# A change to a kernel

A Trainium2 kernel in raw Bass. Each change is traced through the code before it is run; then its result is given, and at the end why.

## The inputs

From the reference program:

~~~python
D_MODEL = 1024
BATCH = 1
SEQ = 512
DEPTH = 2
N_EVEN = (DEPTH + 1) // 2
N_ODD = DEPTH // 2
GDN_HEAD_DIM = 128
GDN_WIDTH = D_MODEL // 2
GDN_HEADS = GDN_WIDTH // GDN_HEAD_DIM
CONV_K = 4
CHUNK = 64
S5_WIDTH = D_MODEL - GDN_WIDTH
S5_GROUP = 16
S5_GROUPS = S5_WIDTH // S5_GROUP
S5_STATE = 64
SB_HEAD_DIM = 128
SB_HEADS = D_MODEL // SB_HEAD_DIM
QBLOCK = 128
FFN_HIDDEN = -(-8 * D_MODEL // (3 * 256)) * 256
EVEN_IN = 4 * GDN_WIDTH + 2 * GDN_HEADS + S5_WIDTH
NORM_EPS = 1e-6
kernel_name = "hybrid_gdn_s5_stickbreak_adaln"
~~~

The reference program's inputs, by name, type and shape:

~~~text
x: float32 [1, 512, 1024]
c: float32 [1, 1024]
ada_w: float32 [2, 1024, 6144]
ada_b: float32 [2, 6144]
norm_mix_w: float32 [2, 1024]
norm_ffn_w: float32 [2, 1024]
ffn_w_in: float32 [2, 1024, 5632]
ffn_w_out: float32 [2, 2816, 1024]
hy_w_in: float32 [1, 1024, 2568]
hy_conv_w: float32 [1, 4, 1536]
hy_a_log: float32 [1, 4]
hy_dt_bias: float32 [1, 4]
hy_head_norm_w: float32 [1, 128]
s5_lam_re: float32 [1, 32, 64]
s5_lam_im: float32 [1, 32, 64]
s5_log_dt: float32 [1, 32]
s5_b_re: float32 [1, 32, 64, 16]
s5_b_im: float32 [1, 32, 64, 16]
s5_c_re: float32 [1, 32, 16, 64]
s5_c_im: float32 [1, 32, 16, 64]
s5_d: float32 [1, 512]
s5_glu_w: float32 [1, 512, 512]
s5_glu_b: float32 [1, 512]
hy_w_out: float32 [1, 1024, 1024]
sb_w_in: float32 [1, 1024, 3072]
sb_w_out: float32 [1, 1024, 1024]
final_norm_w: float32 [1024]
~~~

## The kernel

This version passes the check below. Parts that the changes do not touch are left out, as marked.

~~~python
from contextlib import ExitStack
import numpy as np
import concourse.bass as bass
from concourse import mybir
F32 = mybir.dt.float32
F32R = mybir.dt.float32r
I32 = mybir.dt.int32
ALU = mybir.AluOpType
ACT = mybir.ActivationFunctionType
AX = mybir.AxisListType
P = 128
T = 512
D = 1024
KT = D // P
TT = T // P
# ... lines 16 to 20 left out
G, GH, GP = 32, 16, 64
# ... lines 22 to 24 left out
HALVES = (12, 10)
FT = sum(HALVES)
B_U, B_QKV, B_Z, B_GLU, B_OUT0, B_FF0 = 0, 4, 16, 20, 24, 32
FF_UNITS = 2 * (HALVES[0] + HALVES[1]) + 2 * 16
B_SB = B_FF0 + FF_UNITS
B_OUT1 = B_SB + 24
# ... lines 31 to 42 left out
PI_1 = 6.28125
PI_2 = float(np.float32(0.0019350051879882812))
PI_3 = TWO_PI - PI_1 - PI_2
# ... lines 46 to 51 stand in the diff
          out):
    ctx = ExitStack()
    with ctx:
        base = -(-nc.sbuf_base // 64) * 64
        def at(name, offset, shape, dt=F32):
            return nc.alloc_sbuf_tensor_at(name, shape, dt, offset=base + round(offset * KB))
        h = at("h", 0, [P, KT, T])
        raw = [at(f"raw{s}", 16 + 8 * s, [P, 2048]) for s in range(2)]
        whi = [at(f"whi{s}", 32 + 8 * s, [P, 2048], F32R) for s in range(2)]
        wlo = [at(f"wlo{s}", 48 + 8 * s, [P, 2048], F32R) for s in range(2)]
        hn_hi = at("hn_hi", 64, [P, KT, T], F32R)
        hn_lo = at("hn_lo", 80, [P, KT, T], F32R)
        ff_hi = at("ff_hi", 96, [P, 12, T], F32R)
        ff_lo = at("ff_lo", 120, [P, 12, T], F32R)
        ada1_in = [at(f"ada1_in{s}", 144 + 12 * s, [P, 3072]) for s in range(2)]
        ada1_acc = at("ada1_acc", 168, [P, 3072])
# ... lines 68 to 112 left out
        sb_qk = at("sb_qk", 144, [P, 2, 4, T])
        sb_v = at("sb_v", 160, [P, TT, 4, P])
        zb = [at("zb0", 168, [P, 1280]), at("zb1", 136, [P, 1280])]
        e_b = at("e_b", 173, [P, 1280])
# ... lines 117 to 131 stand in the diff
        S = at("S", 194.5, [P, NH, P])
        sq = small("sq", [P, T])
        sq_sum = small("sq_sum", [P, T])
        diag = small("diag", [P, TT, P])
        vec_a, vec_b = at("vec_a", 202.5, [96, P]), at("vec_b", 203.0, [97, P])
        vb = small("vb", [P, 97])
        ada_bias = small("ada_bias", [P, 96])
        mod = small("mod", [P, 96])
        c_col, c_act = small("c_col", [P, 8]), small("c_act", [P, 8])
        n_scale = small("n_scale", [P, KT])
# ... lines 142 to 155 left out
        EPS_C, ONE_C = cst[:, 0:1], cst[:, 1:2]
        CONV, NMIX, NFFN, NFIN, S5D, GLUB, HNW = 0, 48, 64, 80, 88, 92, 96
        banks = ctx.enter_context(nc.psum_tensor("banks", [P, 8, T], F32))
        bank = [banks[:, i, :] for i in range(8)]
        flat = banks[:, :, :].rearrange("p b t -> p (b t)")
        u_dram = nc.dram_tensor("u_rows_dram", [SC, W, NC], F32, kind="Internal").ap()
        y_dram = nc.dram_tensor("y_rows_dram", [SC, W, NC], F32, kind="Internal").ap()
        def sem(name):
            return ctx.enter_context(nc.semaphore(name))
        raw_in = [sem(f"raw{s}_loaded") for s in range(2)]
        hi_done, lo_done = sem("weights_hi_done"), sem("weights_lo_done")
        block_done, block_free = sem("block_done"), sem("block_free")
# ... lines 168 to 174 left out
        ada1_ld = [sem(f"ada1_loaded{s}") for s in range(2)]
        ada_used, mod_sum, mod_done = sem("ada_tiles_used"), sem("mod_summed"), sem("mod_ready")
        sq_done, sq_added, ss_done = sem("squares_ready"), sem("squares_added"), sem("mean_square_ready")
        sd_done, diag_done, rb_done = sem("norm_root_ready"), sem("norm_diag_ready"), sem("norm_rows_ready")
        h_scaled, hi_norm, hn_done = sem("h_scaled"), sem("hn_hi_done"), sem("hn_done")
# ... lines 180 to 197 left out
        g_done, gc_sum, gc_diff, gates = (sem(n) for n in (
            "g_ready", "g_summed", "g_differences", "gate_factors_ready"))
        conv_tap, conv_done = sem("conv_first_tap"), sem("conv_done")
        silu_done = sem("conv_silu_done")
        gdn_done = sem("gdn_product_done")
        drained = [sem(f"gdn_bank{i}_drained") for i in range(4)]
        qk_sq, qk_root, qn_done, kn_done, kb_done, rv_done = (sem(n) for n in (
            "qk_squares", "qk_root", "q_normed", "k_normed", "k_beta", "v_beta"))
        qd_done, rk_done, kd_done = sem("q_decayed"), sem("rk_ready"), sem("k_decayed")
        dec_exp, dec_done, lt_done, dat_done, x0_done = (sem(n) for n in (
            "decay_exp", "decay_masked", "lt_masked", "dat_ready", "x0_ready"))
        o_done, o_sq_done, o_root, on_done, mo_hi_done, mo_done = (sem(n) for n in (
# ... lines 210 to 223 stand in the diff
        fin_t, fin_copied, out_sem = sem("output_turned"), sem("output_copied"), sem("output_stored")
        def gp(name, hd):
            q = GDN_AT[(name, hd)]
            return q, 4 + q % 4, q // 4 + 1
        def wait_drained(eng, name, hd):
            q = GDN_AT[(name, hd)]
            eng.wait_ge(drained[q % 4], q // 4 + 1)
        def bc(ap, n):
# ... lines 232 to 237 stand in the diff
            def load_slot(n, s, views, first=False):
                if not first:
                    sp.wait_ge(lo_done, n - 1)
                for dst, src in views:
                    sp.dma_start(dst, src).then_inc(raw_in[s], 16)
            def cols(wt, col, k=KT, width=256):
                def views(s):
                    half = k // 2
                    dst = raw[s][:, 0:k * width].rearrange("p (k m) -> p k m", k=k)
                    src = wt[:, bass.ds(col, width)].rearrange("(k p) m -> p k m", p=P)
                    return [(dst[:, 0:half, :], src[:, 0:half, :]), (dst[:, half:k, :], src[:, half:k, :])]
                return views
            def ada0_tile(part, t):
# ... lines 251 to 253 left out
                src = ada_w[0].rearrange("(p t) n -> p t n", t=8)[:, t, part * D:(part + 1) * D]
# ... lines 255 to 295 left out
            sp.wait_ge(y_out, 128)
# ... lines 297 to 303 left out
            with sp.Fori(0, 2) as i:
                for s in range(2):
                    load_slot(12 + 2 * i + s, s, cols(hy_w_out[0], 512 * i + 256 * s)(s))
# ... lines 307 to 313 stand in the diff
                            for two in range(2):
# ... lines 315 to 331 stand in the diff
            with sp.Fori(0, 2) as i:
                for pair in range(2):
                    for kind in range(3):
# ... lines 335 to 341 left out
            for t in range(TT):
                sp.wait_ge(fin_copied, KT)
# ... lines 344 to 347 left out
        def _(pe):
            def pass3(o, lh, ll, rh, rl, first, last):
                pe.matmul(o, lh, rh, start=first, stop=False)
                pe.matmul(o, lh, rl, start=False, stop=False)
                return pe.matmul(o, ll, rh, start=False, stop=last)
            def gemm(unit, b, s, j, rhs_hi, rhs_lo, k_tiles=KT, width=256, pitch=None, units=1):
                mh = whi[s][:, 0:k_tiles * width].rearrange("p (k m) -> p k m", k=k_tiles)
                ml = wlo[s][:, 0:k_tiles * width].rearrange("p (k m) -> p k m", k=k_tiles)
                c0, c1 = j * P, (j + 1) * P
                for k in range(k_tiles):
                    last = pass3(bank[b][:, :], mh[:, k, c0:c1], ml[:, k, c0:c1],
                                 rhs_hi[:, k, :], rhs_lo[:, k, :], k == 0, k == k_tiles - 1)
                last.then_inc(block_done, units)
            def slot_ready(n):
                pe.wait_ge(lo_done, n + 1)
            def four_blocks(slot, unit, rhs_hi, rhs_lo, k_tiles=KT, drained_units=3, first=False):
                for s in range(2):
                    slot_ready(slot + s)
                    for j in range(2):
                        r = 2 * s + j
                        if not first:
                            pe.wait_ge(block_free, unit + r - 3)
                        gemm(unit + r, r, s, j, rhs_hi, rhs_lo, k_tiles)
# ... lines 371 to 379 left out
            def mod_parts(part, accs, n_used):
                pe.wait_ge(ada_used, n_used)
                for n, acc in enumerate(accs):
                    for k in range(KT):
                        m = 8 * (part + n) + k
                        last = pe.matmul(bank[7][:, m:m + 1], acc[:, k * P:(k + 1) * P], ones[:, 0:1],
                                         start=True, stop=True)
                last.then_inc(mod_sum, 1)
# ... lines 388 to 614 left out
            with pe.Fori(0, 2) as i:
                for s in range(2):
                    slot_ready(12 + 2 * i + s)
                    mh = whi[s][:, :].rearrange("p (k m) -> p k m", k=KT)
                    ml = wlo[s][:, :].rearrange("p (k m) -> p k m", k=KT)
                    for j in range(2):
                        r = 2 * s + j
                        pe.wait_ge(block_free, B_OUT0 + 4 * i + r - 3)
                        for k in range(KT):
                            last = pass3(bank[r][:, :], mh[:, k, j * P:(j + 1) * P],
                                         ml[:, k, j * P:(j + 1) * P], mix_hi[k], mix_lo[k],
                                         k == 0, k == KT - 1)
# ... lines 627 to 635 stand in the diff
                            for two in range(2):
                                r = 2 * s + two
                                pe.wait_ge(block_free, unit + 4 * i + r - 3)
# ... lines 639 to 648 stand in the diff
                            slot_ready(slot + 4 * i + s)
# ... lines 650 to 731 stand in the diff
            for k in range(KT):
                pe.wait_ge(h_scaled, 8 * 4 + k + 1)
# ... lines 734 to 740 left out
        def _(act):
            count = [0]
            def step(ins):
                count[0] += 1
                ins.then_inc(act_step, 1)
                act.wait_ge(act_step, count[0])
# ... lines 747 to 810 left out
            def hi(n, s, width=2048, first=False):
                act.wait_ge(raw_in[s], raw_value(n))
                if not first:
                    act.wait_ge(block_done, 2 * (n - 1))
                act.activation(whi[s][:, 0:width], raw[s][:, 0:width], ACT.Copy).then_inc(hi_done, 1)
            def hi_at(n0, i, per, s, width=2048):
                act.wait_ge(raw_in[s], 32 * (n0 // 2 + 1) + 16 * per * i)
                act.wait_ge(block_done, 2 * (n0 - 1) + 2 * per * i)
                act.activation(whi[s][:, 0:width], raw[s][:, 0:width], ACT.Copy).then_inc(hi_done, 1)
# ... lines 820 to 961 left out
            def residual_blocks(unit, slot, n):
                with act.Fori(0, 2) as i:
                    for r in range(4):
                        if r % 2:
                            hi_at(slot + 2 + r // 2, i, 2, r // 2)
                        square(unit + 4 * i + r + 1, n, r, i)
            residual_blocks(B_OUT0, 12, 1)
            norm(1, 24)
            def ffn(layer, slot, unit, n):
                act.preload_act_table(ACT.Silu)
                hidden = FT * layer
                for half, n_f in enumerate(HALVES):
                    with act.Fori(0, n_f // 2) as i:
# ... lines 975 to 981 stand in the diff
                            act.activation(ff_hi[:, 2 * i + s, :], tmp[1][:, :], ACT.Copy)\
                               .then_inc(ff_hi_done, 1)
                    slot, unit, hidden = slot + n_f, unit + 2 * n_f, hidden + n_f
                    final = layer == 1 and half == 1
                    def body(i, last=False):
                        for s in range(4):
                            if not (last and s >= 2):
                                hi_at(slot + 2 + s, i, 4, s % 2, n_f * P if s < 2 else 2048)
                            if half == 1:
                                square(unit + 8 * i + 2 * s + 2, n + 1, s, i)
# ... lines 992 to 994 left out
                    else:
                        with act.Fori(0, 2) as i:
                            body(i)
# ... lines 998 to 1046 stand in the diff
            norm(4, None)
            for k in range(KT):
                act.wait_ge(fin_t, k + 1)
# ... lines 1050 to 1053 left out
        def _(dve):
            count = [0]
            ahead = [None]
            def step(ins):
                count[0] += 1
                ins.then_inc(dve_step, 1)
                dve.wait_ge(dve_step, count[0] if ahead[0] is None else count[0] + ahead[0])
            TTO, TS, STT = dve.tensor_tensor, dve.tensor_scalar, dve.scalar_tensor_tensor
            MUL, ADD, SUB, MAX, MIN = ALU.mult, ALU.add, ALU.subtract, ALU.max, ALU.min
# ... lines 1063 to 1140 left out
            def mod_parts(n, part, parts=2):
                dve.wait_ge(mod_sum, n + 1)
                c_ = slice(8 * part, 8 * (part + parts))
                TTO(mod[:, c_], bank[7][:, c_], ada_bias[:, c_], ADD).then_inc(mod_done, 1)
# ... lines 1145 to 1156 left out
            t0 = bb_t[:, :, :]
# ... lines 1158 to 1162 left out
            TTO(bb_im[:, :, :], bb_im[:, :, :], t0, ADD).then_inc(bb_done, 1)
            mod_parts(0, 0)
            dve.wait_ge(ba_split, 1)
            TTO(w_ba_lo[:, :, :], w_ba[:, :, :], w_ba_hi[:, :, :].bitcast(F32), SUB).then_inc(ba_split, 1)
            def lo(n, s, width=2048):
                dve.wait_ge(hi_done, n + 1)
# ... lines 1169 to 1178 stand in the diff
                    last = TS(diag[:, c_, :], ident[:, :], rstd[:, c_:c_ + 1], None, MUL)
# ... lines 1180 to 1185 stand in the diff
                        if k >= 2:
                            dve.wait_ge(fin_t, k - 1)
                        w_ = vb[:, scale_w + k:scale_w + k + 1]
                    else:
                        if k >= 2:
                            dve.wait_ge(hn_done, 8 * n + k - 1)
                        w_ = n_scale[:, k:k + 1]
                    STT(tmp[k % 2][:, :], h[:, k, :], w_, bank[6], MUL, MUL).then_inc(h_scaled, 1)
                def rest(k):
                    dve.wait_ge(hi_norm, 8 * n + k + 1)
                    STT(hn_lo[:, k, :], tmp[k % 2][:, :], mod[:, shift + k:shift + k + 1],
                        hn_hi[:, k, :].bitcast(F32), ADD, SUB).then_inc(hn_done, 1)
# ... lines 1198 to 1374 left out
            for hd in range(NH):
                q, b, _ = gp("oT", hd)
                dve.wait_ge(gdn_done, q + 1)
                STT(o_z[:, hd, :], bank[b], vb[:, HNW:HNW + 1], z_act[:, hd, :], MUL, MUL).then_inc(oz_done, 1)
            for hd in range(NH):
                dve.wait_ge(mo_hi_done, hd + 1)
                TTO(mo_lo[:, hd, :], o_z[:, hd, :], mo_hi[:, hd, :].bitcast(F32), SUB).then_inc(mo_done, 1)
            def residual(value, b, gate, m, units=1):
# ... lines 1383 to 1393 stand in the diff
            residual_blocks(B_OUT0, 12, 1, 16)
            norm(1, NFFN, 24)
# ... lines 1396 to 1402 stand in the diff
                            dve.wait_ge(gate_act, m + 1)
                            dve.wait_ge(block_free, unit + 4 * i + 2 * s)
                            TTO(tmp[1][:, :], tmp[0][:, :], bank[2 * s + 1], MUL).then_inc(up_mul, 1)
                            lo(slot + 2 + 2 * i + s, s)
# ... lines 1407 to 1428 stand in the diff
                        body(0)
                        body(1, True)
                    else:
# ... lines 1432 to 1469 stand in the diff
        @block.gpsimd
        def _(pool):
            count = [0]
            def step(ins, extra=None):
                count[0] += 1
                ins.then_inc(pool_step, 1)
                pool.wait_ge(pool_step, count[0] if extra is None else count[0] + extra)
            MUL, ADD, SUB = ALU.mult, ALU.add, ALU.subtract
            def select(ap, pattern, start, mult, op=ALU.is_ge, fill=0.0):
                return pool.affine_select(out=ap, in_=ap, compare_op=op, fill=fill, base=start,
                                          pattern=pattern, channel_multiplier=mult)
            pool.memset(EPS_C, EPS)
            pool.memset(ONE_C, 1.0)
# ... lines 1483 to 1493 stand in the diff
                step(select(v, [[-w_, P // w_], [0, w_]], 0, 1))
                step(select(v, [[w_, P // w_], [0, w_]], w_ - 1, -1))
            step(pool.tensor_tensor(level[2][:, :], ones[:, :], level[1][:, :], SUB))
# ... lines 1497 to 1508 left out
            for dst, a_, b_ in ((v_re, c_re, nc_im), (v_im, nc_im, nc_re)):
                d_ = dst[:, :, :, :]
# ... lines 1511 to 1580 left out
            for hd in range(NH):
                pool.wait_ge(dec_exp, hd + 1)
                select(dec[:, hd, :, :], [[0, TT], [1, P]], 0, -1).then_inc(dec_done, 1)
            for hd in range(NH):
                wait_drained(pool, "lt", hd)
                select(LT[:, hd, :, :], [[0, TT], [1, P]], -1, -1).then_inc(lt_done, 1)
                wait_drained(pool, "dT", hd)
# ... lines 1588 to 1612 stand in the diff
        "hy_w_out", "sb_w_in", "sb_w_out", "final_norm_w"]
def kernel(**inputs):
# ... lines 1615 to 1618 left out
    for name in _INS:
        v = np.ascontiguousarray(inputs[name])
        arrays[f"in_{name}_dram"] = v
        args.append(nc.dram_tensor(f"in_{name}_dram", v.shape, mybir.dt.from_np(v.dtype),
                                   kind="ExternalInput").ap())
# ... lines 1624 to 1627 left out
~~~

## The check

Each version is built for the chip and then run in the instruction-level simulator with its race detector on. The run must end, and the outputs must be finite and agree with the reference within bounds. A version can fail by a data race, a semaphore race, a deadlock, NaN or inf, wrong values, a read of memory that it has not written, or a refusal by the build. The simulator fills memory that was never written with NaN and refuses most reads of bytes that still belong to an earlier tile.

## Change 1, to the kernel above

~~~diff
--- before.py
+++ after.py
@@ -46,6 +46,8 @@
 PI_BELOW = float(np.nextafter(np.float32(np.pi), np.float32(0)))
 LN2_1, LN2_2 = 0.693359375, -2.12194440e-4
 ROUND = 12582912.0
+Z_OFF = (0, T, 2 * T, T + 384)
+Z_BANK, Z_COL = tuple(o // T for o in Z_OFF), tuple(o % T for o in Z_OFF)
 def trunk(nc, x, c, ada_w, ada_b, norm_mix_w, norm_ffn_w, ffn_w_in, ffn_w_out, hy_w_in, hy_conv_w,
           hy_a_log, hy_dt_bias, hy_head_norm_w, s5_lam_re, s5_lam_im, s5_log_dt, s5_b_re, s5_b_im,
           s5_c_re, s5_c_im, s5_d, s5_glu_w, s5_glu_b, hy_w_out, sb_w_in, sb_w_out, final_norm_w,
@@ -117,15 +119,15 @@
         sp_hi, sp_lo = at("sp_hi", 178, [P, 1280], F32R), at("sp_lo", 183, [P, 1280], F32R)
         w_b = at("w_b", 112, [P, 1280])
         ones_r, tril_r = at("ones_r", 117, [P, P], F32R), at("tril_r", 117.5, [P, P], F32R)
-        below = at("below", 118, [P, P])
+        ident_r, below_r = at("ident_r", 118, [P, P], F32R), at("below_r", 118.5, [P, P], F32R)
         out_tok = at("out_tok", 96, [P, TT, D])
         cursor = [190.0]
         def small(name, shape, dt=F32):
             t = at(name, cursor[0], shape, dt)
             cursor[0] += -(-int(np.prod(shape[1:])) // 8) * 8 * 4 / KB
             return t
-        ident, ones, triu, strict, tril = (small(n, [P, P])
-                                           for n in ("ident", "ones", "triu", "strict", "tril"))
+        ident, ones, triu, tril, below = (small(n, [P, P])
+                                          for n in ("ident", "ones", "triu", "tril", "below"))
         bd16 = small("bd16", [P, P])
         level = [small(f"level{i}", [P, P]) for i in range(3)]
         tmp = [small(f"tmp{i}", [P, T]) for i in range(2)]
@@ -210,14 +212,13 @@
             "o_done", "o_squares", "o_root", "o_normed", "gdn_half_hi", "gdn_half_ready"))
         gate_act, up_mul, ff_hi_done = (sem(n) for n in (
             "gate_silu", "gate_times_up", "hidden_hi"))
-        qkv_done, sbz, sbz_done, sbe, sb_sp, sb_mask = (sem(n) for n in (
-            "sb_qkv_ready", "sb_scores_done", "sb_scores_copied", "sb_exp", "sb_softplus",
-            "sb_softplus_masked"))
-        sb_spe, sb_hi, sb_lo, sb_c, sb_w, sb_wm, sb_p, sb_o, sbo_hi, sbo_done = (sem(n) for n in (
+        qkv_done, sbz, sbz_done, sbe, sb_sp = (sem(n) for n in (
+            "sb_qkv_ready", "sb_scores_done", "sb_scores_copied", "sb_exp", "sb_softplus"))
+        sb_spe, sb_hi, sb_lo, sb_c, sb_w, sb_p, sb_o, sbo_hi, sbo_done = (sem(n) for n in (
             "sb_log", "sb_softplus_hi", "sb_softplus_split", "sb_sums_done", "sb_exponents",
-            "sb_exponents_masked", "sb_weights", "sb_values_done", "sb_out_hi", "sb_out_ready"))
+            "sb_weights", "sb_values_done", "sb_out_hi", "sb_out_ready"))
         pw0_done = sem("power_zero_set")
-        sb_abs, cons_r, below_done = sem("sb_abs"), sem("rounded_constants"), sem("mask_ready")
+        sb_abs, cons_r = sem("sb_abs"), sem("rounded_constants")
         g_abs, g_ln, beta_done, qk_red, gr_done_, o_red, oz_done, glu_hi = (sem(n) for n in (
             "decay_input_abs", "softplus_log", "beta_ready", "qk_squares_summed", "unused",
             "o_squares_summed", "o_gated", "glu_product_hi"))
@@ -232,6 +233,16 @@
             return ap.unsqueeze(2).to_broadcast([P, ap.shape[1], n])
         def perm(ap):
             return ap.rearrange("p (c j) -> p j c", j=SC)
+        def ada_steps(eng, layer, n_f, body):
+            if layer == 0:
+                body(0, False)
+                with eng.Fori(1, 5) as i:
+                    body(i, True)
+                if n_f > 10:
+                    body(5, False)
+            else:
+                with eng.Fori(0, n_f // 2) as i:
+                    body(i, False)
         block = ctx.enter_context(nc.Block())
         @block.sync
         def _(sp):
@@ -307,7 +318,7 @@
             def ffn(layer, slot):
                 first = 0
                 for half, n_f in enumerate(HALVES):
-                    with sp.Fori(0, n_f // 2) as i:
+                    def in_slots(i):
                         for s in range(2):
                             sp.wait_ge(lo_done, slot + 2 * i + s - 1)
                             dst = raw[s][:, :].rearrange("p (k two m) -> p k two m", k=KT, two=2)
@@ -315,17 +326,14 @@
                                 src = ffn_w_in[layer][:, bass.ds(two * F + (first + s) * P + i * 256, P)]
                                 sp.dma_start(dst[:, :, two, :], src.rearrange("(k p) m -> p k m", p=P))\
                                   .then_inc(raw_in[s], 16)
+                    with sp.Fori(0, n_f // 2) as i:
+                        in_slots(i)
                     slot += n_f
                     rows = ffn_w_out[layer][first * P:(first + n_f) * P, :]
                     with sp.Fori(0, 2) as i:
                         for s in range(4):
                             load_slot(slot + 4 * i + s, s % 2,
                                       cols(rows, 512 * i + 128 * s, k=n_f, width=P)(s % 2))
-                            if layer == 0:
-                                sp.wait_ge(ada_used, 47 + 8 * half + s + 4 * i)
-                                src = ada_w[1].rearrange("(p t) n -> p (t n)", t=8)[
-                                    :, bass.ds(s * 6 * D + half * 3 * D + i * (4 * 6 * D), 3 * D)]
-                                sp.dma_start(ada1_in[s % 2][:, :], src).then_inc(ada1_ld[s % 2], 16)
                     slot += 8
                     first += n_f
             ffn(0, 16)
@@ -627,9 +635,7 @@
                         last.then_inc(block_done, 1)
             norm(1)
             def ffn(layer, slot, unit, n):
-                hidden = FT * layer
                 for half, n_f in enumerate(HALVES):
-                    pe.wait_ge(hn_done, 8 * (n + 1))
                     with pe.Fori(0, n_f // 2) as i:
                         for s in range(2):
                             slot_ready(slot + 2 * i + s)
@@ -639,10 +645,15 @@
                                 mh = whi[s][:, :].rearrange("p (k two m) -> p k two m", k=KT, two=2)
                                 ml = wlo[s][:, :].rearrange("p (k two m) -> p k two m", k=KT, two=2)
                                 for k in range(KT):
+                                    if r == 0:
+                                        pe.wait_ge(hn_done, 8 * n + k + 1)
                                     last = pass3(bank[r][:, :], mh[:, k, two, :], ml[:, k, two, :],
                                                  hn_hi[:, k, :], hn_lo[:, k, :], k == 0, k == KT - 1)
                                 last.then_inc(block_done, 1)
-                    slot, unit, hidden = slot + n_f, unit + 2 * n_f, hidden + n_f
+                    slot, unit = slot + n_f, unit + 2 * n_f
+                    if layer == 0:
+                        mod_parts(6 + 3 * half, [ada1_acc[:, r * D:(r + 1) * D] for r in range(3)],
+                                  56 + 8 * half)
                     pe.wait_ge(block_free, unit)
                     with pe.Fori(0, 2) as i:
                         for s in range(4):
@@ -650,82 +661,108 @@
                             pe.wait_ge(block_free, unit + 8 * i + 2 * s - 3)
                             gemm(0, s, s % 2, 0, ff_hi, ff_lo, n_f, P, units=2)
                     slot, unit = slot + 8, unit + 16
-                    if layer == 0:
-                        mod_parts(6 + 3 * half, [ada1_acc[:, r * D:(r + 1) * D] for r in range(3)],
-                                  56 + 8 * half)
             ffn(0, 16, B_FF0, 1)
             norm(2)
-            off = (0, 512, 1024, 896)
-            z_bank = (0, 1, 2, 1)
-            z_col = (0, 0, 0, 384)
-            pe.wait_ge(hn_done, 24)
             pe.wait_ge(cons_r, 1)
+            def project(p_, m):
+                kind, j = m // 2, m % 2
+                s, unit = (p_ + kind) % 2, B_SB + 6 * p_ + m
+                if j == 0:
+                    slot_ready(54 + 3 * p_ + kind)
+                pe.wait_ge(block_free, unit - 1)
+                mh = whi[s][:, :].rearrange("p (k m) -> p k m", k=KT)
+                ml = wlo[s][:, :].rearrange("p (k m) -> p k m", k=KT)
+                if kind < 2:
+                    for k in range(KT):
+                        if p_ == 0 and m == 0:
+                            pe.wait_ge(hn_done, 16 + k + 1)
+                        last = pass3(bank[6 + j][:, :], mh[:, k, j * P:(j + 1) * P],
+                                     ml[:, k, j * P:(j + 1) * P], hn_hi[:, k, :], hn_lo[:, k, :],
+                                     k == 0, k == KT - 1)
+                else:
+                    for tt in range(2):
+                        t0 = (2 * j + tt) * P
+                        for k in range(KT):
+                            last = pass3(bank[6 + j][:, tt * 256:(tt + 1) * 256],
+                                         hn_hi[:, k, t0:t0 + P], hn_lo[:, k, t0:t0 + P],
+                                         mh[:, k, :], ml[:, k, :], k == 0, k == KT - 1)
+                last.then_inc(block_done, 1)
             def z_of(b0, i):
-                return bank[b0 + z_bank[i]][:, z_col[i]:z_col[i] + T - P * i]
-            with pe.Fori(0, 2) as it:
-                for pair in range(2):
-                    for kind in range(3):
-                        idx = 3 * pair + kind
-                        s = idx % 2
-                        unit = B_SB + 12 * it + 2 * idx
-                        slot_ready(54 + 6 * it + idx)
-                        for j in range(2):
-                            b = (2 * idx + j) % 4
-                            pe.wait_ge(block_free, unit + j - 3)
-                            if kind < 2:
-                                gemm(0, b, s, j, hn_hi, hn_lo)
-                                continue
-                            mh = whi[s][:, :].rearrange("p (k m) -> p k m", k=KT)
-                            ml = wlo[s][:, :].rearrange("p (k m) -> p k m", k=KT)
-                            for tt in range(2):
-                                t0 = (2 * j + tt) * P
-                                for k in range(KT):
-                                    last = pass3(bank[b][:, tt * 256:(tt + 1) * 256],
-                                                 hn_hi[:, k, t0:t0 + P], hn_lo[:, k, t0:t0 + P],
-                                                 mh[:, k, :], ml[:, k, :], k == 0, k == KT - 1)
-                            last.then_inc(block_done, 1)
-                pe.wait_ge(block_free, B_SB + 12 * it + 12)
-                def scores(hd):
+                return bank[b0 + Z_BANK[i]][:, Z_COL[i]:Z_COL[i] + T - P * i]
+            def scores(hd):
+                if hd % 2 == 0:
+                    pe.wait_ge(block_free, B_SB + 3 * hd + 6)
                     if hd > 0:
-                        pe.wait_ge(sbz_done, 4 * it + hd)
-                    for i in range(TT):
-                        last = pe.matmul(z_of(0, i), sb_qk[:, 1, hd, i * P:(i + 1) * P],
-                                         sb_qk[:, 0, hd, i * P:T], start=True, stop=True)
-                    last.then_inc(sbz, 1)
-                def sums(hd):
-                    pe.wait_ge(sb_lo, 4 * it + hd + 1)
-                    if hd > 0:
-                        pe.wait_ge(sb_w, 4 * it + hd)
-                    for i in range(TT):
-                        o = z_of(3, i)
-                        for j in range(i, TT):
-                            lhs = tril_r if j == i else ones_r
-                            oj = o[:, P * (j - i):]
-                            n = T - P * j
-                            pe.matmul(oj, lhs[:, :], sp_hi[:, off[j]:off[j] + n], start=(j == i), stop=False)
-                            last = pe.matmul(oj, lhs[:, :], sp_lo[:, off[j]:off[j] + n],
-                                             start=False, stop=(j == TT - 1))
-                    last.then_inc(sb_c, 1)
-                def values(hd):
-                    pe.wait_ge(sb_p, 4 * it + hd + 1)
-                    if hd >= 2:
-                        pe.wait_ge(sbo_done, 4 * it + hd - 1)
-                    for i in range(TT):
-                        last = pe.matmul(bank[6 + hd % 2][:, P * i:T], sb_v[:, i, hd, :],
-                                         w_b[:, off[i]:off[i] + T - P * i], start=(i == 0),
-                                         stop=(i == TT - 1))
-                    last.then_inc(sb_o, 1)
-                scores(0)
-                for hd in range(4):
-                    if hd < 3:
-                        scores(hd + 1)
-                    sums(hd)
-                    values(hd)
-                pe.wait_ge(sbz_done, 4 * it + 4)
-                pe.wait_ge(sb_w, 4 * it + 4)
-                pe.wait_ge(sbo_done, 4 * it + 4)
-            with pe.Fori(0, 2) as i:
-                four_blocks(66 + 2 * i, B_OUT1 + 4 * i, ff_hi, ff_lo)
+                        pe.wait_ge(sbo_done, hd)
+                else:
+                    pe.wait_ge(sbz_done, hd)
+                n = hd % 4
+                for i in range(TT):
+                    pe.matmul(z_of(0, i), sb_qk[:, 1, n, i * P:(i + 1) * P], sb_qk[:, 0, n, i * P:T],
+                              start=True, stop=False)
+                    last = pe.matmul(z_of(0, i)[:, 0:P], ident_r[:, :], below_r[:, :],
+                                     start=False, stop=True)
+                last.then_inc(sbz, 1)
+            def sums(hd):
+                pe.wait_ge(sb_lo, hd + 1)
+                if hd > 0:
+                    pe.wait_ge(sb_w, hd)
+                for i in range(TT):
+                    o = z_of(3, i)
+                    for j in range(i, TT):
+                        lhs = tril_r if j == i else ones_r
+                        oj = o[:, P * (j - i):]
+                        n = T - P * j
+                        pe.matmul(oj, lhs[:, :], sp_hi[:, Z_OFF[j]:Z_OFF[j] + n], start=(j == i), stop=False)
+                        last = pe.matmul(oj, lhs[:, :], sp_lo[:, Z_OFF[j]:Z_OFF[j] + n],
+                                         start=False, stop=(j == TT - 1))
+                last.then_inc(sb_c, 1)
+            def values(hd):
+                pe.wait_ge(sb_p, hd + 1)
+                pe.wait_ge(sbz_done, hd - hd % 2 + 2)
+                for i in range(TT):
+                    last = pe.matmul(bank[hd % 2][:, P * i:T], sb_v[:, i, hd % 4, :],
+                                     w_b[:, Z_OFF[i]:Z_OFF[i] + T - P * i], start=(i == 0),
+                                     stop=(i == TT - 1))
+                last.then_inc(sb_o, 1)
+            def out_block(m, k0, k1, last_part=True):
+                s, j = (m // 2) % 2, m % 2
+                if k0 == 0:
+                    if j == 0:
+                        slot_ready(66 + m // 2)
+                    pe.wait_ge(block_free, B_OUT1 + m - 1)
+                mh = whi[s][:, :].rearrange("p (k m) -> p k m", k=KT)
+                ml = wlo[s][:, :].rearrange("p (k m) -> p k m", k=KT)
+                for k in range(k0, k1):
+                    last = pass3(bank[6 + j][:, :], mh[:, k, j * P:(j + 1) * P],
+                                 ml[:, k, j * P:(j + 1) * P], ff_hi[:, k, :], ff_lo[:, k, :],
+                                 k == 0, k == KT - 1)
+                if k1 == KT:
+                    last.then_inc(block_done, 1)
+            for m in range(6):
+                project(0, m)
+            for p_ in range(4):
+                def fill(m):
+                    if p_ < 3:
+                        project(p_ + 1, m)
+                    elif m < 2:
+                        out_block(m, 0, 6)
+                a, b = 2 * p_, 2 * p_ + 1
+                fill(0)
+                scores(a)
+                fill(1)
+                scores(b)
+                fill(2)
+                sums(a)
+                fill(3)
+                sums(b)
+                values(a)
+                fill(4)
+                values(b)
+                fill(5)
+            pe.wait_ge(sbo_done, 8)
+            for m in range(KT):
+                out_block(m, 6 if m < 2 else 0, KT)
             norm(3)
             ffn(1, 70, B_FF1, 3)
             norm(4)
@@ -975,7 +1012,6 @@
                         for s in range(2):
                             m = hidden + 2 * i + s
                             act.wait_ge(block_done, unit + 4 * i + 2 * s + 1)
-                            act.wait_ge(up_mul, m)
                             act.activation(tmp[0][:, :], bank[2 * s], ACT.Silu).then_inc(gate_act, 1)
                             hi_at(slot + 2 + s, i, 2, s)
                             act.wait_ge(up_mul, m + 1)
@@ -998,49 +1034,65 @@
                     slot, unit = slot + 8, unit + 16
             ffn(0, 16, B_FF0, 1)
             act.activation(ones_r[:, :], ones[:, :], ACT.Copy)
+            act.activation(ident_r[:, :], ident[:, :], ACT.Copy)
+            act.activation(below_r[:, :], below[:, :], ACT.Copy)
             act.activation(tril_r[:, :], tril[:, :], ACT.Copy).then_inc(cons_r, 1)
             norm(2, 48)
             act.preload_act_table(ACT.Ln)
-            with act.Fori(0, 2) as it:
-                for idx in range(6):
-                    pair, kind = idx // 3, idx % 3
-                    unit = B_SB + 2 * idx
-                    for j in range(2):
-                        b = (2 * idx + j) % 4
-                        act.wait_ge(block_done, unit + 12 * it + j + 1)
-                        if kind < 2:
-                            act.activation(sb_qk[:, kind, 2 * pair + j, :], bank[b], ACT.Copy,
-                                           scale=float(P) ** -0.5 if kind == 0 else 1.0)\
-                               .then_inc(block_free, 1)
-                        else:
-                            act.activation(sb_v[:, 2 * j:2 * j + 2, 2 * pair:2 * pair + 2, :],
-                                           bank[b].rearrange("p (t h d) -> p t h d", t=2, h=2), ACT.Copy)\
-                               .then_inc(block_free, 1)
-                    hi_at(56 + idx, it, 6, idx % 2)
-                def weights_of(hd):
-                    act.wait_ge(sb_wm, 4 * it + hd + 1)
-                    act.activation(w_b[:, :], w_b[:, :], ACT.Exp).then_inc(sb_p, 1)
-                def out_hi(hd):
-                    act.wait_ge(sb_o, 4 * it + hd + 1)
-                    act.activation(ff_hi[:, 4 * it + hd, :], bank[6 + hd % 2], ACT.Copy).then_inc(sbo_hi, 1)
-                for hd in range(4):
-                    n = 4 * it + hd
-                    act.wait_ge(sbz, n + 1)
-                    act.activation(zb[hd % 2][:, :], flat[:, 0:1280], ACT.Copy).then_inc(sbz_done, 1)
-                    if hd > 0:
-                        weights_of(hd - 1)
-                    act.wait_ge(sb_abs, n + 1)
-                    act.activation(e_b[:, :], e_b[:, :], ACT.Exp).then_inc(sbe, 1)
-                    act.wait_ge(sbe, n + 1)
-                    act.activation(e_b[:, :], e_b[:, :], ACT.Ln, bias=ONE_C).then_inc(sb_spe, 1)
-                    act.wait_ge(sb_mask, n + 1)
-                    if hd > 0:
-                        act.wait_ge(sb_c, n)
-                    act.activation(sp_hi[:, :], e_b[:, :], ACT.Copy).then_inc(sb_hi, 1)
-                    if hd > 0:
-                        out_hi(hd - 1)
-                weights_of(3)
-                out_hi(3)
+            def projected(p_, m):
+                kind, j, n = m // 2, m % 2, 2 * (p_ % 2)
+                act.wait_ge(block_done, B_SB + 6 * p_ + m + 1)
+                if kind < 2:
+                    act.activation(sb_qk[:, kind, n + j, :], bank[6 + j], ACT.Copy,
+                                   scale=float(P) ** -0.5 if kind == 0 else 1.0).then_inc(block_free, 1)
+                else:
+                    act.activation(sb_v[:, 2 * j:2 * j + 2, n:n + 2, :],
+                                   bank[6 + j].rearrange("p (t h d) -> p t h d", t=2, h=2), ACT.Copy)\
+                       .then_inc(block_free, 1)
+                if j == 1:
+                    n = 56 + 3 * p_ + kind
+                    hi(n, n % 2)
+            def scores(hd):
+                act.wait_ge(sbz, hd + 1)
+                if hd >= 2:
+                    act.wait_ge(sb_w, hd - 1)
+                act.activation(zb[hd % 2][:, :], flat[:, 0:1280], ACT.Copy).then_inc(sbz_done, 1)
+                act.wait_ge(sb_abs, hd + 1)
+                act.activation(e_b[:, :], e_b[:, :], ACT.Exp).then_inc(sbe, 1)
+                act.wait_ge(sbe, hd + 1)
+                act.activation(e_b[:, :], e_b[:, :], ACT.Ln, bias=ONE_C).then_inc(sb_spe, 1)
+            def softplus_hi(hd):
+                act.wait_ge(sb_sp, hd + 1)
+                if hd > 0:
+                    act.wait_ge(sb_c, hd)
+                act.activation(sp_hi[:, :], e_b[:, :], ACT.Copy).then_inc(sb_hi, 1)
+            def weights_of(hd):
+                act.wait_ge(sb_w, hd + 1)
+                act.activation(w_b[:, :], w_b[:, :], ACT.Exp).then_inc(sb_p, 1)
+            def out_hi(hd):
+                act.wait_ge(sb_o, hd + 1)
+                act.activation(ff_hi[:, hd, :], bank[hd % 2], ACT.Copy).then_inc(sbo_hi, 1)
+            for m in range(6):
+                projected(0, m)
+            for p_ in range(4):
+                def fill(m):
+                    if p_ < 3:
+                        projected(p_ + 1, m)
+                a, b = 2 * p_, 2 * p_ + 1
+                fill(0)
+                scores(a)
+                fill(1)
+                softplus_hi(a)
+                scores(b)
+                fill(2)
+                softplus_hi(b)
+                weights_of(a)
+                fill(3)
+                weights_of(b)
+                out_hi(a)
+                fill(4)
+                out_hi(b)
+                fill(5)
             residual_blocks(B_OUT1, 66, 3)
             norm(3, 72)
             ffn(1, 70, B_FF1, 3)
@@ -1169,10 +1221,6 @@
                 TTO(wlo[s][:, 0:width], raw[s][:, 0:width], whi[s][:, 0:width].bitcast(F32), SUB)\
                     .then_inc(lo_done, 1)
             def norm(n, scale_w, shift):
-                if shift is not None:
-                    dve.wait_ge(mod_done, (1, 3, 4, 5)[n])
-                    step(STT(n_scale[:, :], mod[:, shift + 8:shift + 16], 1.0, vb[:, scale_w:scale_w + 8],
-                             ADD, MUL))
                 dve.wait_ge(sd_done, n + 1)
                 step(dve.reciprocal(rstd[:, :], rstd[:, :]))
                 for c_ in range(TT):
@@ -1180,6 +1228,9 @@
                 last.then_inc(diag_done, 1)
                 if n < 4:
                     dve.memset(sq_sum[:, :], 0.0)
+                    dve.wait_ge(mod_done, (1, 3, 4, 5)[n])
+                    step(STT(n_scale[:, :], mod[:, shift + 8:shift + 16], 1.0, vb[:, scale_w:scale_w + 8],
+                             ADD, MUL))
                 dve.wait_ge(rb_done, n + 1)
                 def scaled(k):
                     if n == 4:
@@ -1383,11 +1434,11 @@
                 dve.wait_ge(block_done, value)
                 STT(h[:, m, :], bank[b], mod[:, bass.ds(gate + m, 1)], h[:, m, :], MUL, ADD)\
                     .then_inc(block_free, units)
-            def residual_blocks(unit, slot, n, gate):
+            def residual_blocks(unit, slot, n, gate, banks_of=(0, 1, 2, 3)):
                 with dve.Fori(0, 2) as i:
                     for r in range(4):
                         m = 4 * i + r
-                        residual(unit + 4 * i + r + 1, r, gate, m)
+                        residual(unit + 4 * i + r + 1, banks_of[r], gate, m)
                         if r % 2:
                             lo(slot + 2 + r // 2 + 2 * i, r // 2)
                         add_square(n, m)
@@ -1396,7 +1447,11 @@
             def ffn(layer, slot, unit, n, gate):
                 hidden = FT * layer
                 for half, n_f in enumerate(HALVES):
-                    with dve.Fori(0, n_f // 2) as i:
+                    if layer == 0:
+                        if half == 1:
+                            dve.wait_ge(mod_sum, 4)
+                        step(dve.memset(ada1_acc[:, :], 0.0))
+                    def hidden_tiles(i, with_ada):
                         for s in range(2):
                             m = hidden + 2 * i + s
                             dve.wait_ge(block_done, unit + 4 * i + 2 * s + 2)
@@ -1407,22 +1462,21 @@
                             dve.wait_ge(ff_hi_done, m + 1)
                             TTO(ff_lo[:, 2 * i + s, :], tmp[1][:, :], ff_hi[:, 2 * i + s, :].bitcast(F32), SUB)\
                                 .then_inc(block_free, 2)
+                            if with_ada:
+                                dve.wait_ge(ada1_ld[s], 64 * half + 16 * i)
+                                dve.wait_ge(ada_used, 46 + 8 * half + s + 2 * i)
+                                STT(ada1_acc[:, :], ada1_in[s][:, :], c_act[:, bass.ds(i * 2 + (s - 2), 1)],
+                                    ada1_acc[:, :], MUL, ADD).then_inc(ada_used, 1)
+                    ada_steps(dve, layer, n_f, hidden_tiles)
                     slot, unit, hidden = slot + n_f, unit + 2 * n_f, hidden + n_f
                     if layer == 0:
-                        if half == 1:
-                            dve.wait_ge(mod_sum, 4)
-                        step(dve.memset(ada1_acc[:, :], 0.0))
+                        mod_parts(3 + half, 6 + 3 * half, 3)
                     def body(i, last=False):
                         for s in range(4):
                             m = 4 * i + s
                             residual(unit + 8 * i + 2 * s + 2, s, gate, m, units=2)
                             if not (last and s >= 2):
                                 lo(slot + 2 + s + 4 * i, s % 2, n_f * P if s < 2 else 2048)
-                            if layer == 0:
-                                dve.wait_ge(ada1_ld[s % 2], 16 * (4 * half + s // 2 + 1) + 32 * i)
-                                dve.wait_ge(ada_used, 48 + 8 * half + s + 4 * i)
-                                STT(ada1_acc[:, :], ada1_in[s % 2][:, :], c_act[:, bass.ds(s + 4 * i, 1)],
-                                    ada1_acc[:, :], MUL, ADD).then_inc(ada_used, 1)
                             if half == 1:
                                 add_square(n + 1, m)
                     if layer == 1 and half == 1:
@@ -1432,38 +1486,46 @@
                         with dve.Fori(0, 2) as i:
                             body(i)
                     slot, unit = slot + 8, unit + 16
-                    if layer == 0:
-                        mod_parts(3 + half, 6 + 3 * half, 3)
             ffn(0, 16, B_FF0, 1, 40)
             norm(2, NMIX + 8, 48)
-            with dve.Fori(0, 2) as it:
-                for idx in range(6):
-                    lo(56 + idx + 6 * it, idx % 2)
-                def exponents(hd):
-                    dve.wait_ge(sb_c, 4 * it + hd + 1)
-                    if hd > 0:
-                        dve.wait_ge(sb_o, 4 * it + hd)
-                    TTO(w_b[:, :], zb[hd % 2][:, :], flat[:, 3 * T:3 * T + 1280], SUB).then_inc(sb_w, 1)
-                def out_lo(hd):
-                    dve.wait_ge(sbo_hi, 4 * it + hd + 1)
-                    TTO(ff_lo[:, 4 * it + hd, :], bank[6 + hd % 2], ff_hi[:, 4 * it + hd, :].bitcast(F32), SUB)\
-                        .then_inc(sbo_done, 1)
-                for hd in range(4):
-                    n = 4 * it + hd
-                    dve.wait_ge(sbz_done, n + 1)
-                    dve.wait_ge(sb_lo, n)
-                    STT(e_b[:, :], zb[hd % 2][:, :], -1.0, zb[hd % 2][:, :], MUL, MIN).then_inc(sb_abs, 1)
-                    if hd > 0:
-                        exponents(hd - 1)
-                    dve.wait_ge(sb_spe, n + 1)
-                    STT(e_b[:, :], zb[hd % 2][:, :], 0.0, e_b[:, :], MAX, ADD).then_inc(sb_sp, 1)
-                    dve.wait_ge(sb_hi, n + 1)
-                    TTO(sp_lo[:, :], e_b[:, :], sp_hi[:, :].bitcast(F32), SUB).then_inc(sb_lo, 1)
-                    if hd > 0:
-                        out_lo(hd - 1)
-                exponents(3)
-                out_lo(3)
-            residual_blocks(B_OUT1, 66, 3, 64)
+            def scores(hd):
+                dve.wait_ge(sbz_done, hd + 1)
+                if hd > 0:
+                    dve.wait_ge(sb_lo, hd)
+                STT(e_b[:, :], zb[hd % 2][:, :], -1.0, zb[hd % 2][:, :], MUL, MIN).then_inc(sb_abs, 1)
+                dve.wait_ge(sb_spe, hd + 1)
+                STT(e_b[:, :], zb[hd % 2][:, :], 0.0, e_b[:, :], MAX, ADD).then_inc(sb_sp, 1)
+            def softplus_lo(hd):
+                dve.wait_ge(sb_hi, hd + 1)
+                TTO(sp_lo[:, :], e_b[:, :], sp_hi[:, :].bitcast(F32), SUB).then_inc(sb_lo, 1)
+            def exponents(hd):
+                dve.wait_ge(sb_c, hd + 1)
+                if hd > 0:
+                    dve.wait_ge(sb_o, hd)
+                TTO(w_b[:, :], zb[hd % 2][:, :], flat[:, 3 * T:3 * T + 1280], SUB).then_inc(sb_w, 1)
+            def out_lo(hd):
+                dve.wait_ge(sbo_hi, hd + 1)
+                TTO(ff_lo[:, hd, :], bank[hd % 2], ff_hi[:, hd, :].bitcast(F32), SUB).then_inc(sbo_done, 1)
+            def next_lo(p_, kind):
+                if p_ < 4:
+                    n = 56 + 3 * p_ + kind
+                    lo(n, n % 2)
+            for kind in range(3):
+                next_lo(0, kind)
+            for p_ in range(4):
+                a, b = 2 * p_, 2 * p_ + 1
+                scores(a)
+                softplus_lo(a)
+                next_lo(p_ + 1, 0)
+                scores(b)
+                exponents(a)
+                softplus_lo(b)
+                next_lo(p_ + 1, 1)
+                exponents(b)
+                out_lo(a)
+                out_lo(b)
+                next_lo(p_ + 1, 2)
+            residual_blocks(B_OUT1, 66, 3, 64, (6, 7, 6, 7))
             norm(3, NFFN + 8, 72)
             ffn(1, 70, B_FF1, 3, 88)
             norm(4, NFIN, None)
@@ -1483,11 +1545,12 @@
             pool.memset(ones[:, :], 1.0)
             step(pool.memset(ident[:, :], 0.0))
             select(ident[:, :], [[-1, P]], 0, 1, ALU.not_equal, 1.0).then_inc(consts, 1)
-            for m_ in (triu, strict, tril, bd16, level[0], level[1]):
+            pool.memset(below[:, :], 0.0)
+            for m_ in (triu, tril, bd16, level[0], level[1]):
                 last = pool.memset(m_[:, :], 1.0)
             step(last)
             select(triu[:, :], [[1, P]], 0, -1)
-            select(strict[:, :], [[1, P]], -1, -1)
+            select(below[:, :], [[1, P]], -1, -1, fill=-1e30)
             select(tril[:, :], [[-1, P]], 0, 1)
             for m_, w_ in ((bd16, 16), (level[0], 32), (level[1], 64)):
                 v = m_[:, :].rearrange("p (b x) -> p b x", x=w_)
@@ -1588,25 +1651,14 @@
                 pool.wait_ge(lt_done, hd + 1)
                 pool.tensor_tensor(DaT[:, hd, :, :], LT[:, hd, :, :],
                                    bd16[:, :].unsqueeze(1).to_broadcast([P, TT, P]), MUL).then_inc(dat_done, 1)
-            off = (0, 512, 1024, 896)
-            pool.wait_ge(cons_r, 1)
-            step(pool.memset(below[:, :], 0.0))
-            select(below[:, :], [[1, P]], -1, -1, fill=-1e30).then_inc(below_done, 1)
-            pool.wait_ge(below_done, 1)
-            with pool.Fori(0, 2) as it:
-                for hd in range(5):
-                    if hd > 0:
-                        pool.wait_ge(sb_w, 4 * it + hd)
-                        for i in range(TT):
-                            d_ = w_b[:, off[i]:off[i] + P]
-                            last = pool.tensor_tensor(d_, d_, below[:, :], ADD)
-                        last.then_inc(sb_wm, 1)
-                    if hd < 4:
-                        pool.wait_ge(sb_sp, 4 * it + hd + 1)
-                        for i in range(TT):
-                            d_ = e_b[:, off[i]:off[i] + P]
-                            last = pool.tensor_tensor(d_, d_, strict[:, :], MUL)
-                        last.then_inc(sb_mask, 1)
+            for half in range(2):
+                with pool.Fori(1, 5) as i:
+                    for s in range(2):
+                        pool.wait_ge(ada_used, 45 + 8 * half + s + 2 * i)
+                        pool.wait_ge(block_done, B_FF0)
+                        src = ada_w[1].rearrange("(p t) n -> p (t n)", t=8)[
+                            :, bass.ds(i * (2 * 6 * D) + (s - 2) * 6 * D + half * 3 * D, 3 * D)]
+                        pool.dma_start(ada1_in[s][:, :], src).then_inc(ada1_ld[s], 16)
 _INS = ["x", "c", "ada_w", "ada_b", "norm_mix_w", "norm_ffn_w", "ffn_w_in", "ffn_w_out", "hy_w_in",
         "hy_conv_w", "hy_a_log", "hy_dt_bias", "hy_head_norm_w", "s5_lam_re", "s5_lam_im",
         "s5_log_dt", "s5_b_re", "s5_b_im", "s5_c_re", "s5_c_im", "s5_d", "s5_glu_w", "s5_glu_b",
~~~

### Trace

1. The hunks, in order.
- `Z_OFF = (0, 512, 1024, 896)`, `Z_BANK = (0,1,2,1)`, `Z_COL = (0,0,0,384)`: constants.
- `below` moves into `small`; `strict` goes; `ident_r`, `below_r` new at 118 and 118.5 KiB.
- Semaphores `sb_mask`, `sb_wm`, `below_done` removed.
- `ada_steps`: trips 1 to 4 add the ada work.
- SP `ffn`: ada1 loads removed.
- PE `ffn`: `hn_done` wait per k; `mod_parts` earlier. PE attention: projections in banks 6/7, mask by matmul, values in banks 0/1, `out_block` in 6/7.
- ACT `ffn`: `act.wait_ge(up_mul, m)` removed. ACT attention unrolled.
- DVE `norm`: `n_scale` moved. DVE `ffn`: ada accumulation moved into the hidden loop. DVE attention unrolled; residual from banks 6/7.
- Pool: `below` built at start; ada1 loads by SWDGE.

2. `tmp[0]` without `up_mul >= m`: can Silu m overwrite it under DVE's multiply m-1? ACT still runs `act.wait_ge(up_mul, m + 1)` in step m-1, that is `up_mul >= m`, before step m. Closed by that line.

3. ada1 accumulation on DVE. The old waits give the count: `mod_parts(..., 56 + 8 * half)` after eight adds, so `ada_used` is 48 before the first add of half 0. Add number j = 2(i-1)+s waits `46 + 8*half + s + 2*i`: i=1, s=0 gives 48; i=4, s=1 gives 55; half 1 starts at 56. Each add waits for the one before. `ada1_ld[s] >= 64*half + 16*i`: 16, 32, 48, 64, then 80 to 128, one DMA each. Column `i*2 + s - 2` runs 0 to 7 and matches the Pool offset `(2i+s-2)*6D`. The memset of half 1 waits `mod_sum >= 4`, after PE has read `ada1_acc`.

4. Pool loads. Load j waits `45 + 8*half + s + 2*i` = 47 + j + 8·half. Load j=2 waits 49, after add 0 read slot 0; load j=7 waits 54, after add 5. Half 1, j=0 waits 55, after add 6; j=1 waits 56. Slot reuse is ordered, and one DMA per semaphore is in flight.

5. The first two loads. They write 144 to 168 KiB and wait `ada_used >= 47/48` and `block_done >= 32`. Is that region still read by layer-0 buffers? Unit 32 is the last `B_OUT0` matmul block, so every `mix` operand, and with it the GDN and S5 results, has been consumed. The buffers of lines 68 to 112 are left out. The memset of `ada1_acc` (168 to 180) follows `residual_blocks(B_OUT0)` and `norm(1)` on DVE; the residual waited for `block_done >= 32` as well.

6. `mod_parts` moved. PE waits `ada_used >= 56`, reached at trip 4, then writes bank 7, unused in the FFN. DVE waits `mod_sum >= 4`; PE needs only `ada_used`, so no cycle. In half 1 PE writes bank 7 again: DVE's half-0 read precedes adds 8 to 15, each self-waiting on `ada_used`, and PE waits 64. Closed.

7. `block_free` counting. ACT increments it in `projected` for 24 units, DVE from `B_OUT1` on. `project` waits `unit - 1`: the unit two back, same bank `6 + j`, is drained. For unit `B_SB`, bank 6 holds the norm rows, read by `scaled(k)`; the first matmul waits only `hn_done >= 17`. With `start=True` it overwrites bank 6 at k=0. Has DVE finished reading bank 6 for k = 2 to 7 by then?

8. Following that. `scaled(k)` reads `bank[6]` in `STT(tmp[k % 2][:, :], h[:, k, :], w_, bank[6], MUL, MUL)`, and for k >= 2 first waits `hn_done >= 8*n + k - 1`. With n=2: `scaled(2)` waits 17, `scaled(3)` waits 18, `scaled(7)` waits 22. PE in `project(0, 0)`, with `j = 0`, runs `pe.wait_ge(hn_done, 16 + k + 1)` and at k=0 writes `bank[6 + j]` = bank 6 once `hn_done` is 17. That same value 17 is what releases `scaled(2)`. `scaled(3)` cannot start before `hn_done >= 18`, so nothing puts its read ahead of the PE write.

9. Do the other waits of `project(0, 0)` hold PE back? `cons_r >= 1` comes before ACT's `norm(2, 48)`. `slot_ready(54)` is `lo_done >= 55`: DVE's last FFN trip does `lo(slot + 2 + s + 4*i)` with slot 46, i=1, s=2, which is 54, before `norm(2)`. `block_free >= B_SB - 1` is met at the end of the FFN. The removed line `pe.wait_ge(hn_done, 24)` was the one that covered all eight reads, and the old projections used banks 0 to 3 only. PE's `norm(2)` body is left out; the FFN's new per-k wait and `gemm` show no printed wait for 24, and the old explicit wait followed it. So a PE write to bank 6 and DVE reads of bank 6 for k = 2 to 7 are unordered. The Trainium skill, PSUM — Partial Sum Buffer, states that two engines on one bank and quadrant collide without arbitration. This is a data race on every schedule, and the norm rows are also destroyed.

10. The FFN's per-k `hn_done` wait writes `bank[r]`, r in 0 to 3, so it does not meet bank 6; each k reads `hn_hi/hn_lo[:, k]` after `8n + k + 1`.

11. Score accumulation. For each i, a `start=True` matmul is followed directly by the mask matmul on its first 128 columns. i=3 clears bank 1's bits after group i=1 is complete. Correct. With z near -1e30: abs term gives exp 0, ln 1 = 0, max(z,0) = 0, weight exp(-1e30) = 0. Finite.

12. `below` on Pool: memset, then `step(last)` on a later memset, then `select`. The step waits for the last memset, on the same partitions per core. ACT's copy comes far later; the ordering through later semaphores lies in left-out lines. `ident_r`, `below_r` at 118 to 119 overlap `ff_hi` (96 to 120); they are written beside `ones_r`, after ACT's final `square` wait on the FFN, and `ff_hi[:, hd]` for hd < 8 ends at 112.

13. Attention buffers. `projected(p+1, 0)` writes `sb_qk` heads `2*((p+1)%2)+j`, other than those in use; pair p+2 reuses them after `block_done` of a later PE unit. `values` into bank `hd % 2` waits `sbz_done >= a + 2`, both copies done; `scores` of an even head waits `sbo_done >= hd`. `zb` reuse waits `sb_w >= hd - 1`. `out_block(m, 0, 6)` reads heads 0 to 5: fill(0) at p_=3 runs before `scores(6)` and its `sbo_done >= 6` wait; only `sbo_done >= 4` is known. Heads 4 and 5 of `ff_hi/ff_lo`: `slot_ready(66)` needs `lo(66)`, which is `next_lo(3, 1)`, issued before `out_lo(4)`. A second, later race.

14. Weighing. The bank 6 conflict of steps 7 to 9 is met first and is certain unless PE's unseen `norm` waits for `hn_done`. The unordered read of `ff_lo[:, 4:6]` in step 13 follows. No build refusal or earlier deadlock showed. The forecast is a data race.

Verdict before the run: it fails with a data race (chance of passing: 3 in 100).

### Result

The version failed with a data race.

~~~text
PsumBankConflict: PSUM bank conflict (core 0): PE WRITE(banks) and the earlier DVE READ(banks) both use PSUM bank 6, partitions 0-31, and nothing orders them: the earlier instruction is DVE instruction #568 and engine PE is only synchronized with DVE instructions through #567.
Prior Instruction I-8156 : DVE TensorScalarPtr wait:S[hn_done]>=17 out=[dt.float32@tmp0_152_set:[[512, 128], [1, 512]]] in=[dt.float32@h_49_set+1024:[[4096, 128], [1, 512]], dt.float32@n_scale_165_set+2:[[8, 128], [1, 1]], dt.float32@banks_set+3072:[[4096, 128], [1, 512]]] op0=AluOpType.mult reverse0=False op1=AluOpType.mult reverse1=False apply_transpose=False is_tensor_scalar_addr=False is_scalar_tensor_tensor=True is_tensor_tensor_scan=False negate_second_output=False  update:S[h_scaled]++1
Current Instruction I-3493 :  PE Matmult wait:S[hn_done]>=17 out=[dt.float32@banks_set+3072:[[4096, 128], [1, 512]]] in=[dt.float32r@hn_hi_56_set:[[4096, 128], [1, 512]], dt.float32r@whi0_52_set:[[2048, 128], [1, 128]]] start_tensor_calc=True stop_tensor_calc=False tile_size=(128, 128) tile_position=(0, 0) 
~~~

## Trying a fix

Steps 7 to 9 found this fault. DVE #568, waiting `hn_done` >= 17, reads bank 6 in `scaled(2)`; PE's matmul waits the same 17. PE needs all eight `h_scaled` increments, hence 24. Step 13's early `ff_hi`/`ff_lo` read likewise needs `sbo_done` >= 6.

~~~diff
--- before.py
+++ after.py
@@ -676,4 +676,6 @@
                     for k in range(KT):
                         if p_ == 0 and m == 0:
+                            if k == 0:
+                                pe.wait_ge(h_scaled, 24)
                             pe.wait_ge(hn_done, 16 + k + 1)
                         last = pass3(bank[6 + j][:, :], mh[:, k, j * P:(j + 1) * P],
@@ -732,4 +734,5 @@
                         slot_ready(66 + m // 2)
                     pe.wait_ge(block_free, B_OUT1 + m - 1)
+                    pe.wait_ge(sbo_done, 6)
                 mh = whi[s][:, :].rearrange("p (k m) -> p k m", k=KT)
                 ml = wlo[s][:, :].rearrange("p (k m) -> p k m", k=KT)
~~~

Three norms of eight make `h_scaled` 24 after the last bank 6 read, and the per-k `hn_done` waits remain. `scaled(7)` needs only `hn_done` 22, so no cycle forms. `sbo_done` reaches 6 from `out_lo(5)`, whose producers precede `fill(0)` of the last pair on PE, ACT and DVE. No memory is added. The main risk is a further race behind the first stop, likely in left-out buffers or in the Pool loads into 144 to 168 KiB. Chance of passing: 77 in 100.

The patched version passed the check.

The run confirms that the two waits together suffice for the check; neither was run alone, and the patched version was not run on a chip. The `h_scaled` wait cures the bank 6 race. It gives up the overlap of the first projection matmul with the norm's last scalings, while the per-k `hn_done` waits stay. `sbo_done >= 6` mends the code's second race and is redundant from m=1 on.

## Why change 1 failed

The message, and PSUM — Partial Sum Buffer of the Trainium skill, give the rule: two engines may not use one bank and quadrant at once. Before the change `pe.wait_ge(hn_done, 24)` protected these reads, and projections used banks 0 to 3. A chip would be harmed: the skill page reports a collision error with wrong reads, and the matmul can overwrite rows that `scaled(2)` to `scaled(7)` still need.

The trace in hindsight. The forecast was right, and step 8 decided it. Step 5 misnumbers one unit: the `B_OUT0` blocks are units 24 to 31 and unit 32 is `B_FF0`; it is the count `block_done >= 32` that marks the last `B_OUT0` block as done, so the step's conclusion holds.

The failing result settles the doubt of steps 9 and 14: PE's left-out `norm` body holds no wait covering these reads. Steps 5 and 12 also rested on left-out lines; those lines stand in the patched version, whose pass settles them for the simulator only.

Step 13's second race was never reported, as the first run stopped earlier and the patched version already held a wait against it. It concerns m=0 alone, since `scores(6)` waits `sbo_done >= 6` before m=1. The step names too much, for it did not test `out_block`'s `block_free` wait. At m=0 that count is reached by `projected(3, 4)`, which ACT runs after `out_hi(4)`, so `ff_hi` of head 4 was already ordered. `ff_lo` of heads 4 and 5 and `ff_hi` of head 5 were not.

To carry over. When a whole-stage wait is split into per-tile waits, or a matmul output moves to another PSUM bank, list every reader of that bank that the old wait covered. Check that some wait ahead of the first new write to the bank, on whichever semaphore, can pass only after the last such read.
